# A change to a kernel

A Trainium2 kernel in raw Bass. Each change is traced through the code before it is run; then its result is given, and at the end why.

## The inputs

From the reference program:

~~~python
D_MODEL = 1024
BATCH = 1
SEQ = 256
DEPTH = 2
GRID_W = 64
CTX_LEN = 256
HEAD_DIM = 64
BLK = 128
WINDOW = 128
ROPE_THETA = 10000.0
EPS = 1e-6
NEG = -1e30
N_HEADS_A = 8
N_KV_A = 2
GROUP_A = N_HEADS_A // N_KV_A
N_HEADS_B = 8
N_KV_B = 2
GROUP_B = N_HEADS_B // N_KV_B
QA_W = N_HEADS_A * HEAD_DIM
KVA_W = N_KV_A * HEAD_DIM
QB_W = N_HEADS_B * HEAD_DIM
KVB_W = N_KV_B * HEAD_DIM
IN_AB = QA_W + 2 * KVA_W + QB_W + 2 * KVB_W
AB_SPLITS = (QA_W, QA_W + KVA_W, QA_W + 2 * KVA_W, QA_W + 2 * KVA_W + QB_W, QA_W + 2 * KVA_W + QB_W + KVB_W)
MIX_AB = QA_W + QB_W
N_HEADS_C = 8
DV_C = 2 * HEAD_DIM
IN_C = 3 * N_HEADS_C * DV_C
MIX_C = N_HEADS_C * DV_C
N_GROUPS = 4
EXPERTS_PER_GROUP = 8
N_EXPERTS = N_GROUPS * EXPERTS_PER_GROUP
TOP_K = 2
D_EXPERT = 512
N_EVEN = (DEPTH + 1) // 2
N_ODD = DEPTH // 2
NSA_HEADS = 8
NSA_KV_GROUPS = 2
NSA_HEAD_DIM = 64
NSA_BRANCHES = 3
CMP_BLOCK = 32
CMP_STRIDE = 16
CMP_HIDDEN = 256
SEL_BLOCK = 64
N_SELECT = 16
N_LOCAL = 2
MLA_HEADS = 8
def setup_inputs(seed=0):
    out = dict(first_inputs(seed))
    for name, value in second_inputs(seed + 1).items():
        if name != "x":
            out[name + "_2"] = value
    return out
def setup_inputs(seed=0):
    import zlib
    import numpy as np
    out = dict(_drawn_inputs(seed))
    spreads = {}
    factors = {'norm_mix': 3.235,
     'qn_a': 8.0,
     'kn_a': 8.0,
     'sink_a': 8.0,
     'qn_b': 8.0,
     'kn_b': 8.0,
     'qn_c': 6.568,
     'kn_c': 6.87,
     'lam_c': 2.722,
     'b_group': 5.61,
     'b_expert': 8.0,
     'cmp_pos_k_2': 7.8,
     'mla_q_norm_2': 8.0,
     'mla_kv_norm_2': 3.194,
     'nsa_out_norm_2': 4.353,
     'mla_out_norm_2': 4.192,
     'mlp_norm_2': 2.843}
    for name, (base, spread) in spreads.items():
        noise = np.random.default_rng([zlib.crc32(name.encode()), seed]).standard_normal(out[name].shape)
        drawn = base * np.exp(spread * noise) if base else spread * noise
        out[name] = __import__('jax').numpy.asarray(drawn.astype(out[name].dtype))
    for name, factor in factors.items():
        out[name] = (out[name] * factor).astype(out[name].dtype)
    return out
~~~

## The kernel

This version passes the check below. Parts that the changes do not touch are left out, as marked.

~~~python
from contextlib import ExitStack, contextmanager
import numpy as np
import concourse.bass as bass
from concourse import mybir
P = 128
D = 1024
KB = D // P
DEPTH = 2
SEQ = 256
CTX = 256
TOK = SEQ + CTX
HD = 64
# ... lines 13 to 20 left out
SCALE = HD ** -0.5
MLA_D = 96
MLA_SCALE = MLA_D ** -0.5
# ... lines 24 to 43 left out
EXPERT_LAPS = [(PAIRS - 1 - n) // 2 for n in LEAD_PAIRS]
# ... lines 45 to 63 left out
    at, out = 0, {}
    for name, width in spec:
# ... lines 66 to 68 left out
def constants():
    c = {}
    part = np.arange(P)
# ... lines 72 to 77 left out
    rows, cols = np.repeat(np.arange(4, dtype=np.float32), 64), np.tile(np.arange(64, dtype=np.float32), 4)
# ... lines 79 to 89 left out
    keep = np.concatenate([(end[None] <= q[t][:, None]) for t in range(2)], 1)
# ... lines 91 to 106 left out
        self.places, self.at, self.count, self.user = EARLY_PLACES, 0, 0, {}
    def resize(self, size):
        self.places, self.at = list(range(size)), 0
    def take(self):
        slot = self.places[self.at % len(self.places)]
        before = self.user.get(slot)
# ... lines 113 to 117 left out
    def __init__(self, sem, unit=1):
        self.sem, self.unit, self.n, self.laps = sem, unit, 0, []
# ... lines 120 to 127 left out
    def next(self, more=1):
        self.n += more
        return self.value()
# ... lines 131 to 142 left out
def build(nc, t):
# ... lines 144 to 148 left out
    with ctx:
        def sb(name, shape, dt=f32):
            return ctx.enter_context(nc.sbuf_tensor(name, shape, dt))
        def sem(name):
            return ctx.enter_context(nc.semaphore(name))
# ... lines 154 to 156 left out
        hT = sb("hT", [P, KB, TOK])
        hX = hT[:, 0:4, :].rearrange("p a (b n) -> p (a b) n", n=SEQ)
        gate = sb("gate", [P, 2, 2, D])
        rows = sb("rows", [P, 4, D])
        arena = sb("arena", [P, 18432])
        psum = ctx.enter_context(nc.psum_tensor("psum", [P, 8, 512], f32))
        def pa(name, at=0, width=None):
            o, w = par_at[name]
            return par[:, o + at:o + at + (width or w - at)]
        def co(name, at=0, width=None):
            o, w = con_at[name]
            return con[:, o + at:o + at + (width or w - at)]
# ... lines 169 to 187 left out
        sumsq = sb("sumsq", [P, 3, 8])
# ... lines 189 to 191 left out
        nbias, psums, esink, rden, mx = (sb(n, [P, 4, 8]) for n in ("nbias", "psums", "esink", "rden", "mx"))
# ... lines 193 to 198 left out
        probs = arena[:, 12288:14336].rearrange("p (b n) -> p b n", b=2)
        probsT = arena[:, 14336:16384].rearrange("p (b n) -> p b n", b=2)
# ... lines 201 to 207 left out
        oA = rows
# ... lines 209 to 251 left out
        PR = arena[:, 0:2 * IN2].rearrange("p (t n) -> p t n", t=2)
# ... lines 253 to 258 left out
        vBD = arena[:, 9152:9664].rearrange("p (h n) -> p h n", h=8)
# ... lines 260 to 272 left out
        gs = spare[:, 3392:3440].rearrange("p (t n) -> p t n", t=2)
# ... lines 274 to 280 left out
        G_ATTN, G_Q, G_KV, G_MIX, G_MLP = 0, 16, 20, 22, 38
# ... lines 282 to 299 left out
        params_in, consts_in, x_in, out_done = (sem(n) for n in ("params_in", "consts_in", "x_in", "out_done"))
        first_in = sem("first_in")
        zeroed = sem("zeroed")
        loaded = [sem(f"loaded{i}") for i in range(23)]
        used = sem("used")
        mm_v, v_free = sem("mm_v"), sem("v_free")
        mm_a, a_free = sem("mm_a"), sem("a_free")
        v_step, a_step, p_step = sem("v_step"), sem("a_step"), sem("p_step")
        c_ready, mod_row = sem("c_ready"), sem("mod_row")
        x_tile = sem("x_tile")
        x_ready, ss_ready, rs_done, xn_ready, gain_ready = (sem(n) for n in ("x_ready", "ss_ready", "rs_done", "xn_ready", "gain_ready"))
        hs_ready, hs_done, rows_ready = sem("hs_ready"), sem("hs_done"), sem("rows_ready")
        att_s, att_m, att_e, att_t, att_tv, att_ta, att_pv, att_o = (
            sem(n) for n in ("att_s", "att_m", "att_e", "att_t", "att_tv", "att_ta", "att_pv", "att_o"))
        ab_scored, ab_biased, ab_exp, ab_inverse, ab_spread, ab_copied, ab_turned, ab_tv, ab_ta, ab_pv, ab_out = (
            sem("ab_" + n) for n in ("scored", "biased", "exp", "inverse", "spread", "copied", "turned", "tv", "ta", "pv", "out"))
        c_scored, c_biased, c_exp, c_mixed, c_turned, c_ta, c_pv, c_out = (
            sem("c_" + n) for n in ("scored", "biased", "exp", "mixed", "turned", "ta", "pv", "out"))
# ... lines 318 to 323 stand in the diff
        x_fetched = [sem(f"x_fetched{b}") for b in range(2)]
        c_normed, c_squared, c_rooted, c_last = (sem("c_" + n) for n in ("normed", "squared", "rooted", "last"))
        value_product, value_sum, value_copied, value_made = (sem("value_" + n) for n in ("product", "sum", "copied", "made"))
        hrow_ready = sem("hrow_ready")
        x_half, route_ready, columns_stored, columns_in = sem("x_half"), sem("route_ready"), sem("columns_stored"), sem("columns_in")
        gate_columns, gate_turned, gate_taken, gate_stored = (
            sem("gate_" + n) for n in ("columns", "turned", "taken", "stored"))
        gate_in = [sem(f"gate_in{w}") for w in range(2)]
        kv_turned = sem("kv_turned")
        half_in, half_ready, half_used, relu_done, sums_ready = (sem(n) for n in ("half_in", "half_ready", "half_used", "relu_done", "sums_ready"))
        o_turned, o_taken, mix_ready, mix_done = (sem(n) for n in ("o_turned", "o_taken", "mix_ready", "mix_done"))
        rounds_ready = sem("rounds_ready")
        late = [{n: sem(f"late_{n}{l}") for n in ("loaded", "free", "product", "v", "a", "step", "round", "added")} for l in range(2)]
# ... lines 337 to 346 left out
        def steps_ab():
            out = []
            for tile in (2, 3, 0, 1):
                nk = 512 if tile >= 2 else 256
                wide = 512 // nk
                for kind in range(2):
                    for j in range(4 // wide):
                        out.append(dict(tile=tile, nk=nk, wide=wide, kind=kind, pair=j * wide, kv=2 * kind + j * wide // 2,
                                        first=j == 0, last=j == 4 // wide - 1, unit=len(out), head=2 * j * wide))
# ... lines 356 to 361 left out
        AB_WIDE = sum(g["nk"] == 512 for g in AB_STEPS)
        ADDS = [[(2, 0), (3, 0), (2, 1), (3, 1), (0, 0), (1, 0), (0, 1), (1, 1)], [(0, 0), (1, 0), (0, 1), (1, 1)]]
        C_STEPS = [(tile, h) for tile in range(2) for h in range(8)]
        def groups_2():
            out = []
            for m in (0, 1):
                nk = P * (m + 1)
                def half(x, h):
                    return x[64 * (h % 2):64 * (h % 2) + 64]
                q = [half(qT2, h)[:, h // 2, P * m:P * m + P] for h in range(8)]
# ... lines 372 to 378 stand in the diff
                        hs = list(range(h0, h0 + 1024 // nk))[:8]
                        g = dict(nk=nk, heads=hs, mask=(P * m, co("causal")), sink=None, dv=HD)
                        if kind != "mla":
# ... lines 382 to 395 stand in the diff
              dict(norm=[(0, 2, 1), (4, 4, 2)], v=(128, 128, 0), q=(256, 2, 4), k=(0, 0)),
              dict(norm=[(0, 4, 2), (4, 2, 3)], v=(384, 128, 128), q=(0, 2, 6), k=(256, 2))]
        def turn_bank(l, j):
            return 4 if j == 3 else 2 * ((11 * l + 9 + j // 2) % 2) + j % 2
        def score_at(g, u):
            half = len(g["heads"]) // 2
            return 512 * (u // half) + g["nk"] * (u % half) if g.get("parted") else g["nk"] * u
        def width(g):
            return g["nk"] * len(g["heads"])
# ... lines 405 to 408 left out
        def _(pool):
# ... lines 410 to 415 left out
            ss, hs, step = Tally(ss_ready), Tally(hs_ready), Tally(p_step)
# ... lines 417 to 421 left out
            def rsqrt_rows(nt):
                pool.wait_ge(ss_ready, ss.next())
                rsqrt(rstd[:, 0, 0:nt], sumsq[:, 0, 0:nt], D).then_inc(rs_done, 1)
            def rsqrt_half(r):
                pool.wait_ge(ss_ready, ss.next())
                rsqrt(rstd[:, 0, 2 * r:2 * r + 2], sumsq[:, 0, 2 * r:2 * r + 2], D).then_inc(rs_done, 1)
            def rsqrt_heads(jobs, n, width=8):
                for j in range(jobs):
                    pool.wait_ge(hs_ready, hs.next())
                    b = 1 + (hs.n - 1) % 2
                    rsqrt(rstd[:, b, 0:width], sumsq[:, b, 0:width], n).then_inc(hs_done, 1)
# ... lines 433 to 436 left out
            def mixes(l):
                for m in range(2):
                    pool.wait_ge(mix_ready, 2 * l + m + 1)
# ... lines 440 to 445 stand in the diff
                pool.wait_ge(c_out, 4 * q + 4)
# ... lines 447 to 492 left out
            rsqrt_heads(2 * 2 + 2 * 4, HD)
# ... lines 494 to 498 left out
            for l in range(DEPTH):
                rsqrt_rows(2)
# ... lines 501 to 506 stand in the diff
                pool.wait_ge(ss_ready, ss.next())
                rsqrt(rstd[:, 0, m:m + 1], sumsq[:, 0, m:m + 1], D).then_inc(rs_done, 1)
        @block.scalar
        def _(act):
# ... lines 511 to 518 left out
            def so_far(sem):
                return own.setdefault(sem.name, Tally(sem)).next()
# ... lines 521 to 565 left out
            def norm(n, which, tiles):
                act.wait_ge(gain_ready, n + 1)
                for r in (1, 0)[2 - len(tiles) // 2:]:
                    cols = slice(SEQ * (len(tiles) // 2 - 1 - r), SEQ * (len(tiles) // 2 - r))
                    for k in (2, 6):
# ... lines 571 to 573 left out
                        for j in range(2):
                            inst = act.activation(dst[:, k + j, cols], bank[:, SEQ * j:SEQ * j + SEQ], ACT.Identity,
                                                  bias=modT[n // 2][:, 24 * which + k + j, r:r + 1], scale=gain[:, which, k + j, r:r + 1])
                        inst.then_inc(a_free, 1)
                        act.wait_ge(a_free, so_far(a_free))
            def norm2(g):
                for m in range(2):
                    act.wait_ge(mm_a, jobs.next())
                    bank = next_bank()
                    for j in range(4):
                        inst = act.activation(hT[:, 4 + j, P * m:P * m + P], bank[:, P * j:P * j + P], ACT.Copy, scale=g2[:, g + 4 + j:g + 5 + j])
# ... lines 585 to 596 stand in the diff
                    act.wait_ge(mm_a, jobs.next())
                    bank = next_bank()
                    for b in range(3):
                        g = G_Q + 2 * l + b if b < 2 else G_KV + l
                        inst = act.activation(cqT[:, b, P * m:P * m + P], bank[:, P * b:P * b + P], ACT.Copy, scale=g2[:, g:g + 1])
                    inst.then_inc(a_free, 1)
                def query_T(m):
                    act.wait_ge(mm_a, jobs.next())
                    act.activation(qT2[:, :, P * m:P * m + P], next_bank().rearrange("p (h n) -> p h n", h=4), ACT.Copy).then_inc(a_free, 1)
                def up_T(dst, m):
                    for j in range(2):
                        act.wait_ge(mm_a, jobs.next())
                        bank = next_bank()
                        act.activation(dst[0:MLA_D, 4 * j:4 * j + 4, P * m:P * m + P],
                                       bank[0:MLA_D, :].rearrange("p (h n) -> p h n", h=4), ACT.Copy).then_inc(a_free, 1)
                def keys_T(which, m):
                    act.wait_ge(mm_a, jobs.next())
                    act.activation(kSD[:, which, :, P * m:P * m + P], next_bank()[:, 0:256].rearrange("p (g n) -> p g n", g=2), ACT.Copy).then_inc(a_free, 1)
# ... lines 615 to 666 left out
            def heads_c():
                for c in range(4):
                    for tile in range(4) if c >= 2 else (2, 3):
# ... lines 670 to 673 left out
                        if c < 2:
                            cols = slice(P * (tile - 2), P * (tile - 2) + P)
                            act.activation(qC[:, 4 * c:4 * c + 4, cols], bank, ACT.Copy).then_inc(a_free, 1)
                            act.wait_ge(a_free, so_far(a_free))
                        else:
                            act.activation(kT[:, 4 * c - 8:4 * c - 4, P * tile:P * tile + P], bank, ACT.Copy).then_inc(a_free, 1)
                            act.wait_ge(a_free, so_far(a_free))
            def values_c():
# ... lines 682 to 688 stand in the diff
                    s = psum[:, 2 * (b % 2):2 * (b % 2) + 2, :].rearrange("p a n -> p (a n)")
                    if g["sink"] is not None:
                        act.activation(esink[:, b, 0:heads], mx[:, b, 0:heads], ACT.Exp)
                    for u in range(heads):
                        at = score_at(g, u)
                        inst = act.activation(probs[:, b % 2, nk * u:nk * u + nk], s[:, at:at + nk], ACT.Exp,
                                              bias=nbias[:, b, u:u + 1], scale=g["scale"], accum_out=psums[:, b, u:u + 1])
# ... lines 696 to 701 stand in the diff
                        act.activation(probsT[:, (turned.n - 1) % 2, 512:1024], psum[:, 5, :], ACT.Copy).then_inc(att_ta, 1)
                        act.wait_ge(att_ta, so_far(att_ta))
# ... lines 704 to 711 stand in the diff
                    act.wait_ge(ab_biased, n + 1)
                    nk, heads = g["nk"], 2 * g["wide"]
                    s = flat(2 * (n % 2))
                    if not g["kind"]:
                        act.activation(esink[:, b, 0:heads], mx[:, b, 0:heads], ACT.Exp)
                    for u in range(heads):
                        inst = act.activation(probs_ab[b][:, nk * u:nk * u + nk], s[:, nk * u:nk * u + nk], ACT.Exp,
                                              bias=nbias[:, b, u:u + 1], accum_out=psums[:, b, u:u + 1])
                    inst.then_inc(ab_exp, 1)
                def evac(n):
                    if AB_STEPS[n]["nk"] == 512:
                        act.wait_ge(ab_turned, n + 1)
                        act.activation(probsT[:, n % 2, 512:1024], psum[:, 5, :], ACT.Copy).then_inc(ab_ta, 1)
# ... lines 725 to 741 left out
            def attention_c():
                def exps(n):
                    b = n % 4
                    act.wait_ge(c_biased, n + 1)
                    for u in range(2):
                        inst = act.activation(probs_c[b][:, 512 * u:512 * u + 512], psum[:, 2 * (n % 2) + u, :], ACT.Exp,
                                              bias=nbias[:, b, u:u + 1], accum_out=psums[:, b, u:u + 1])
                    inst.then_inc(c_exp, 1)
# ... lines 750 to 768 left out
            def outputs_T(nt, gains=None):
                for k in range(1, KB, 2):
                    act.wait_ge(mm_a, jobs.next())
                    bank = next_bank()
                    scale = 1.0 if gains is None else gains[:, 0:1]
# ... lines 774 to 906 left out
            chunks.n += 4
            moe(1)
# ... lines 909 to 915 stand in the diff
                mlp()
                chunks.n += 32
            final_squares()
        @block.vector
        def _(dve):
            jobs, chunks = Tally(mm_v), Tally(used)
            heads_done, norms_done = Tally(hs_done), Tally(rs_done)
            scored, expd, turned, valued = Tally(att_s), Tally(att_e), Tally(att_t), Tally(att_pv)
# ... lines 924 to 926 left out
            def so_far(sem):
                return own.setdefault(sem.name, Tally(sem)).next()
# ... lines 929 to 943 left out
                dve.tensor_scalar(nsink[:, :], pa("sink"), -1.0, None, ALU.mult)
# ... lines 945 to 1050 left out
            def heads_ab():
                for j in range(12):
# ... lines 1053 to 1063 left out
                    keep = None
                    if b["v"]:
                        s0, w, d0 = b["v"]
                        keep = (vA[:, tile, d0:d0 + w], s0)
# ... lines 1068 to 1135 left out
            def attention(l, groups):
                def maxima(g):
                    dve.wait_ge(att_s, scored.next())
                    b, nk, heads = (scored.n - 1) % 4, g["nk"], len(g["heads"])
# ... lines 1140 to 1146 left out
                    if g["mask"]:
                        at, m = g["mask"]
                        w = m.shape[-1]
                        if g.get("parted"):
                            part = s[:, :, :, at:at + w]
                            m = m[:, None, None, :].to_broadcast([P, 2, heads // 2, w])
                        else:
                            part = s[:, :, at:at + w]
                            m = m[:, None, :].to_broadcast([P, heads, w])
                        dve.tensor_tensor(part, part, m, ALU.add).then_inc(v_step, 1)
# ... lines 1157 to 1159 left out
                    if g["sink"] is None:
                        dve.tensor_scalar(nbias[:, b, 0:heads], mx[:, b, 0:heads], -g["scale"], None, ALU.mult).then_inc(att_m, 1)
                        dve.wait_ge(att_m, so_far(att_m))
                    else:
                        h = g["sink"]
                        dve.scalar_tensor_tensor(nbias[:, b, 0:heads], mx[:, b, 0:heads], -g["scale"], nsink[:, h:h + heads], ALU.mult, ALU.min).then_inc(v_step, 1)
# ... lines 1166 to 1168 left out
                def evac(g):
                    dve.wait_ge(att_t, turned.next())
# ... lines 1171 to 1223 stand in the diff
                    dve.wait_ge(ab_scored, n + 1)
                    nk, heads = g["nk"], 2 * g["wide"]
                    s = flat(2 * (n % 2)).rearrange("p (u n) -> p u n", u=heads)
                    if g["kind"]:
                        dve.tensor_reduce(nbias[:, b, 0:heads], s, AX, ALU.max, negate=True).then_inc(ab_biased, 1)
                        return
                    if g["tile"] >= 2:
                        at = P if g["tile"] == 2 else 0
                        part = s[:, :, CTX + at:CTX + at + P]
                        m = co("window", at=SEQ * (g["tile"] - 2) + at, width=P)
                        dve.tensor_tensor(part, part, m[:, None, :].to_broadcast([P, heads, P]), ALU.add).then_inc(v_step, 1)
                        dve.wait_ge(v_step, so_far(v_step))
                    dve.tensor_reduce(mx[:, b, 0:heads], s, AX, ALU.max, negate=True).then_inc(v_step, 1)
                    dve.wait_ge(v_step, so_far(v_step))
                    sink = nsink[:, g["head"]:g["head"] + heads].rearrange("p (t s) -> p s t", s=2)
                    top, bias = (x[:, b, 0:heads].rearrange("p (s t) -> p s t", s=2) for x in (mx, nbias))
                    dve.tensor_tensor(bias, top, sink, ALU.min).then_inc(v_step, 1)
                    dve.wait_ge(v_step, so_far(v_step))
                    dve.tensor_tensor(top, bias, sink, ALU.subtract).then_inc(ab_biased, 1)
                def inverse(n):
# ... lines 1244 to 1246 left out
                    den = psums[:, b, 0:heads]
# ... lines 1248 to 1259 left out
                def finish(g):
                    dve.wait_ge(ab_copied, g["unit"] + 1)
                    dve.wait_ge(ab_pv, g["unit"] + 1)
                    cols = slice(P * g["tile"], P * g["tile"] + P)
                    dve.tensor_tensor(hT[:, 4 * g["kind"]:4 * g["kind"] + 4, cols], psum[:, 6, :].rearrange("p (k n) -> p k n", k=4),
                                      inv_rows.rearrange("p (k n) -> p k n", k=4), ALU.mult).then_inc(ab_out, 1)
# ... lines 1266 to 1278 left out
            def attention_c():
                def maxima(n):
                    dve.wait_ge(c_scored, n + 1)
                    s = flat(2 * (n % 2)).rearrange("p (u n) -> p u n", u=2)
                    dve.tensor_reduce(nbias[:, n % 4, 0:2], s, AX, ALU.max, negate=True).then_inc(c_biased, 1)
# ... lines 1284 to 1293 left out
                last = len(C_STEPS)
# ... lines 1295 to 1517 left out
            def moe(l):
# ... lines 1519 to 1653 left out
                add_pair(ADDS[l], last=True)
                dve.memset(mark[:, 0:1], 0.0).then_inc(x_ready, 1)
                dve.wait_ge(x_ready, so_far(x_ready))
            def scaled_T(dst, bank, g):
                return dve.tensor_tensor(dst, bank.rearrange("p (k n) -> p k n", k=4), g2[:, g:g + 4, None].to_broadcast([P, 4, P]), ALU.mult)
            def row_T(m, g):
                dve.wait_ge(mm_v, jobs.next())
                scaled_T(hT[:, 0:4, P * m:P * m + P], next_bank(), g).then_inc(v_free, 1)
# ... lines 1662 to 1668 stand in the diff
                dve.wait_ge(mix_done, 2 * l + 2)
                for h in range(2):
# ... lines 1671 to 1695 left out
            def project2(l):
# ... lines 1697 to 1717 left out
                def latent(m):
                    kept(m, LATENT)
                    q, kv, kr = (PR[:, m, at:at + n] for at, n in ((CQ2, 256), (CKV2, P), (KR2, 32)))
# ... lines 1721 to 1735 left out
                def query_up(m):
# ... lines 1737 to 1743 left out
                    part = q.rearrange("p (h n) -> p h n", h=8)[:, :, HD:MLA_D]
# ... lines 1745 to 1753 left out
                def kv_up(m):
                    k = k_rows[m].rearrange("p (h n) -> p h n", h=8)
                    for j in range(2):
                        kv = taken(m and j, 1).rearrange("p (h n) -> p h n", h=4)
# ... lines 1758 to 1794 left out
            def compress():
# ... lines 1796 to 1804 left out
                dve.wait_ge(v_free, so_far(v_free))
                dve.wait_ge(mm_v, jobs.next())
# ... lines 1807 to 1814 stand in the diff
                    inst.then_inc(v_step, 1)
                    dve.wait_ge(v_step, so_far(v_step))
# ... lines 1817 to 1940 left out
        def _(pe):
# ... lines 1942 to 1946 left out
            expd, tv, ta = Tally(att_e), Tally(att_tv), Tally(att_ta)
# ... lines 1948 to 2038 left out
            def raw_T(m, c):
# ... lines 2040 to 2043 left out
                def turn():
                    pe.wait_ge(*((x_tile, 9 + m) if c else (x_half, m + 1)))
                    pe.wait_ge(free, need)
                    for k in range(4):
                        inst = transpose(bank[:, P * k:P * k + P], X[:, 2 + m, 512 * c + P * k:512 * c + P * k + P])
                    inst.then_inc(mm_v if c else mm_a, 1)
                return turn
            def columns512(w, m, last, tokens=hT, meanwhile=None):
                turn = raw_T(*meanwhile) if meanwhile else None
# ... lines 2053 to 2061 left out
            def value_products():
# ... lines 2063 to 2071 left out
                def first(p, banks):
# ... lines 2073 to 2099 left out
            def heads(blocks, tiles_of, turn, modulate=False, context_behind=None, behind=None):
# ... lines 2101 to 2126 left out
                if behind:
                    first, rest = behind()
# ... lines 2129 to 2161 left out
                    inst = transpose(bank[:, P * j:P * j + P], R[b][:, P * j:P * j + P])
                inst.then_inc(mm_a, 1)
# ... lines 2164 to 2174 stand in the diff
                    if h:
                        pe.wait_ge(o_taken, 4 * l + 4)
                    for m in range(2):
                        for c in range(2):
                            pe.wait_ge(v_free, v_done.value(back=3))
                            bank = v_bank()
                            for i in range(4):
                                inst = pe.matmul(bank, hT[:, 4 * h + i, P * m:P * m + P], w[c][:, i, :], start=i == 0, stop=i == 3)
                            inst.then_inc(used if m else mm_v, 1)
# ... lines 2184 to 2189 stand in the diff
                pe.wait_ge(a_free, a_done.value())
                base = att_n[0]
                att_n[0] += len(groups)
                def scores(n):
                    g = groups[n]
                    if base + n >= 2:
                        pe.wait_ge(att_e, base + n - 1)
                    s = psum[:, 2 * ((base + n) % 2):2 * ((base + n) % 2) + 2, :].rearrange("p a n -> p (a n)")
                    order = range(len(g["scores"]))
                    if g.get("parted"):
                        order = [u for pair in zip(order[:len(order) // 2], order[len(order) // 2:]) for u in pair]
                    for u in order:
                        q, k = g["scores"][u]
                        at = score_at(g, u)
# ... lines 2204 to 2210 stand in the diff
                    p = probs[:, (base + n) % 2, :]
                    for b in range(width(groups[n]) // P):
                        inst = transpose(psum[:, 4 + b // 4, P * (b % 4):P * (b % 4) + P], p[:, P * b:P * b + P])
                    inst.then_inc(att_t, 1)
                def values(n):
# ... lines 2216 to 2243 stand in the diff
                pe.wait_ge(a_free, a_done.value())
                def half(x, s):
                    return x[64 * s:64 * s + 64]
                def scores(n):
                    g = AB_STEPS[n]
                    nk, cols = g["nk"], slice(P * g["tile"], P * g["tile"] + P)
                    if n >= 2:
                        pe.wait_ge(ab_exp, n - 1)
                    for t in range(g["wide"]):
                        for s in range(2):
                            inst = pe.matmul(psum[:, 2 * (n % 2) + s, nk * t:nk * t + nk], half(qT, s)[:, 4 * g["kind"] + g["pair"] + t, cols],
                                             half(kD, s)[:, g["kv"], 0:nk], start=True, stop=True)
                    inst.then_inc(ab_scored, 1)
# ... lines 2257 to 2269 left out
                def turn(n):
                    pe.wait_ge(ab_exp, n + 1)
                    if n:
                        evacuated(n)
                    p = probs_ab[n % 4]
                    for b in range(8):
                        inst = transpose(psum[:, 4 + b // 4, P * (b % 4):P * (b % 4) + P], p[:, P * b:P * b + P])
                    inst.then_inc(ab_turned, 1)
                def values(n):
# ... lines 2279 to 2283 left out
                    pT = probsT[:, n % 2, :].rearrange("p (s t b n) -> p s t b n", s=2, t=wide, b=blocks)
# ... lines 2285 to 2302 left out
            def attention_c():
                pe.wait_ge(value_made, 7)
                pe.wait_ge(a_free, a_done.value())
                def scores(n):
                    tile, h = C_STEPS[n]
                    if n >= 2:
                        pe.wait_ge(c_exp, n - 1)
                    for s in range(2):
                        x = slice(64 * s, 64 * s + 64)
                        inst = pe.matmul(psum[:, 2 * (n % 2) + s, :], qC[x, h, P * tile:P * tile + P], kT[x, h, :], start=True, stop=True)
                    inst.then_inc(c_scored, 1)
                def turn(n):
                    pe.wait_ge(c_mixed, n + 1)
                    if n >= 2:
                        pe.wait_ge(c_ta, n - 1)
                    for b in range(4):
                        inst = transpose(psum[:, 4 + n % 2, P * b:P * b + P], probs_c[n % 4][:, P * b:P * b + P])
                    inst.then_inc(c_turned, 1)
# ... lines 2321 to 2340 left out
            def output(tiles):
# ... lines 2342 to 2429 left out
            def moe(l):
# ... lines 2431 to 2439 left out
                if l:
# ... lines 2441 to 2444 left out
                    def part(m, c):
# ... lines 2446 to 2584 left out
            def turn(parts):
                pe.wait_ge(rows_ready, rws.next())
                for part in parts:
                    pe.wait_ge(a_free, a_done.value(back=3))
                    bank = a_bank()
                    for j, x in enumerate(part):
                        inst = transpose(bank[0:x.shape[-1], P * j:P * j + P], x)
                    inst.then_inc(mm_a, 1)
# ... lines 2593 to 2691 left out
            def mlp(l):
# ... lines 2693 to 2714 left out
                for c in range(8):
                    lower, upper = (x.rearrange("p (k n) -> p k n", k=2) for x in weights(2))
                    for j in range(2):
# ... lines 2718 to 2730 left out
                        if i < 15:
# ... lines 2732 to 2737 left out
                            p4 = product("p4", a22, t4, 4)
# ... lines 2739 to 2791 left out
        def _(sp):
# ... lines 2793 to 2812 left out
            def experts(l):
                def part(pair, j):
# ... lines 2815 to 2976 left out
    heads = np.concatenate([g[n][0] for n in ("qn_a", "kn_a", "qn_b", "kn_b", "qn_c", "kn_c")])
# ... lines 2978 to 3010 left out
~~~

## The check

Each version is built for the chip and then run in the instruction-level simulator with its race detector on. The run must end, and the outputs must be finite and agree with the reference within bounds. A version can fail by a data race, a semaphore race, a deadlock, NaN or inf, wrong values, a read of memory that it has not written, or a refusal by the build. The simulator fills memory that was never written with NaN and refuses most reads of bytes that still belong to an earlier tile.

## Change 1, to the kernel above

~~~diff
--- before.py
+++ after.py
@@ -318,6 +318,7 @@
         routed, exp_ready, chosen, pick_ready, sil_ready = (
             sem(n) for n in ("routed", "exp_ready", "chosen", "pick_ready", "sil_ready"))
         final_in, c_in = sem("final_in"), sem("c_in")
+        att_w, att_p, nsa_summed, nsa_squared, mix_sums = (sem(n) for n in ("att_w", "att_p", "nsa_summed", "nsa_squared", "mix_sums"))
         blanked, x_zeroed, x_placed, x_scattered, x_turned = (sem(n) for n in ("blanked", "x_zeroed", "x_placed", "x_scattered", "x_turned"))
         h_stored, table_in, slots_ready = sem("h_stored"), sem("table_in"), sem("slots_ready")
         first_gathered, second_ready = sem("first_gathered"), sem("second_ready")
@@ -372,7 +373,7 @@
                 parted = [0, 2, 4, 6, 1, 3, 5, 7]
                 out.append(dict(nk=16, heads=parted, mask=(0, co("cmp_add", at=16 * m, width=16)), sink=None, dv=HD, scale=SCALE,
                                 scores=[(q[h], half(kC, h)[:, h // 4, :]) for h in parted], pv_all=vBD, parted=True,
-                                gate=(m, 0), keep=co("cmp_keep", at=16 * m, width=1), out=oA[:, m, 0:512], first=True))
+                                gate=(m, 0), keep=co("cmp_keep", at=16 * m, width=1), kv=None))
                 for kind in ("sel", "win", "mla"):
                     w = 0 if kind == "sel" else 1
                     for h0 in range(0, 8, 1024 // nk):
@@ -382,14 +383,14 @@
                             hs = hs[0::2] + hs[1::2]
                             g.update(heads=hs, parted=True)
                         if kind == "mla":
-                            g.update(scale=MLA_SCALE, out=oA[:, m, 512 + HD * h0:512 + HD * (hs[-1] + 1)],
+                            g.update(scale=MLA_SCALE, at=HD * h0, out=oA[:, m, 512 + HD * h0:512 + HD * (hs[-1] + 1)],
                                      scores=[(qM[0:MLA_D, h, P * m:P * m + P], kM[0:MLA_D, h, 0:nk]) for h in hs],
                                      pv=[[VM[:, b, HD * h:HD * h + HD] for b in range(m + 1)] for h in hs])
                         else:
                             v0 = VW2 if w else VS2
-                            g.update(scale=SCALE, out=oA[:, m, HD * h0:HD * (h0 + len(hs))], gate=(m, 1 + w), first=False,
+                            g.update(scale=SCALE, gate=(m, 1 + w), kv=sorted({h // 4 for h in hs}),
                                      scores=[(q[h], half(kSD, h)[:, w, h // 4, 0:nk]) for h in hs],
-                                     pv=[[PR[:, b, v0 + HD * (h // 4):v0 + HD * (h // 4) + HD] for b in range(m + 1)] for h in hs])
+                                     v=[[PR[:, b, v0 + HD * kv:v0 + HD * kv + HD] for b in range(m + 1)] for kv in range(2)])
                         out.append(g)
             return out
         AB = [dict(norm=[(0, 8, 0)], v=None, q=(0, 4, 0), k=None),
@@ -440,6 +441,13 @@
                     rsqrt(rstd[:, 1 + m, 0:2], sumsq[:, 1 + m, 0:2], 512).then_inc(mix_done, 1)
             def latents():
                 rsqrt_heads(2, 256, 2)
+            def weighted(l):
+                weighed = [(n, g) for n, g in enumerate(groups_2()) if "gate" in g]
+                for i, (n, g) in enumerate(weighed):
+                    pool.wait_ge(att_w, len(weighed) * l + i + 1)
+                    b, heads, nk = (11 * l + n) % 4, len(g["heads"]), g["nk"]
+                    p = probs[:, b % 2, 0:heads * nk].rearrange("p (u n) -> p u n", u=heads)
+                    pool.tensor_tensor(p, p, rden[:, b, 0:heads, None].to_broadcast([P, heads, nk]), ALU.mult).then_inc(att_p, 1)
             def norm_four(q):
                 o = oA[:, q // 2, 512 * (q % 2):512 * (q % 2) + 512]
                 heads = o.rearrange("p (h n) -> p h n", h=4)
@@ -501,6 +509,7 @@
                 if not l:
                     pads2()
                 latents()
+                weighted(l)
                 mixes(l)
                 rsqrt_rows(2)
             for m in range(2):
@@ -585,12 +594,15 @@
                     inst.then_inc(a_free, 1)
                 squares([2, 3])
                 own[a_free.name].n += 2
+            def nsa_squares(l, m):
+                act.wait_ge(o_taken, 4 * l + m + 1)
+                act.activation(rows[:, m, 0:512], psum[:, 6, :], ACT.Square).then_inc(nsa_squared, 1)
             def mix_squares(l):
+                act.wait_ge(mix_sums, l + 1)
+                act.activation(sumsq[:, 1:3, 0], psum[:, 5, 0:2], ACT.Copy)
                 for m in range(2):
-                    for h in range(2):
-                        act.wait_ge(att_o, 11 * l + (4, 4, 9, 11)[2 * m + h])
-                        inst = act.activation(arena[:, 16384 + 1024 * m + 512 * h:16896 + 1024 * m + 512 * h], oA[:, m, 512 * h:512 * h + 512], ACT.Square, accum_out=sumsq[:, 1 + m, h:h + 1])
-                    inst.then_inc(mix_ready, 1)
+                    act.wait_ge(att_o, 3 * l + (1, 3)[m])
+                    act.activation(arena[:, 16384 + 1024 * m:16896 + 1024 * m], oA[:, m, 512:1024], ACT.Square, accum_out=sumsq[:, 1 + m, 1:2]).then_inc(mix_ready, 1)
             def project2(l):
                 act.wait_ge(zeroed, 2)
                 def latent_T(m):
@@ -682,7 +694,7 @@
                 for p in range(2):
                     act.wait_ge(value_product, 7 * p + 1)
                     act.activation(value_m1[p], psum[:, VALUE_BANKS[p][0], :], ACT.Copy).then_inc(value_copied, 1)
-            def attention(groups):
+            def attention(l, groups):
                 def exps(g):
                     act.wait_ge(att_m, exps_in.next())
                     b, nk, heads = (exps_in.n - 1) % 4, g["nk"], len(g["heads"])
@@ -696,6 +708,7 @@
                     inst.then_inc(att_e, 1)
                     act.wait_ge(att_e, so_far(att_e))
                 exps(groups[0])
+                exps(groups[1])
                 for n in range(len(groups)):
                     act.wait_ge(att_t, turned.next())
                     if width(groups[n]) == 1024:
@@ -704,8 +717,10 @@
                     else:
                         act.activation(mark[:, 1:2], par[:, 0:1], ACT.Copy).then_inc(att_ta, 1)
                         act.wait_ge(att_ta, so_far(att_ta))
-                    if n + 1 < len(groups):
-                        exps(groups[n + 1])
+                    if n + 2 < len(groups):
+                        exps(groups[n + 2])
+                    if n in (3, 9):
+                        nsa_squares(l, n // 9)
             def attention_ab():
                 def exps(n):
                     g, b = AB_STEPS[n], n % 4
@@ -909,7 +924,7 @@
             for l in range(DEPTH):
                 norm2(G_ATTN + KB * l)
                 project2(l)
-                attention(groups_2())
+                attention(l, groups_2())
                 mix_squares(l)
                 chunks.n += 4
                 norm2(G_MLP + KB * l)
@@ -1171,53 +1186,53 @@
                     w = min(512, width(g))
                     dve.tensor_copy(probsT[:, (turned.n - 1) % 2, 0:w], psum[:, 4, 0:w]).then_inc(att_tv, 1)
                     dve.wait_ge(att_tv, so_far(att_tv))
-                def output(g):
-                    dve.wait_ge(att_pv, valued.next())
-                    dve.wait_ge(att_e, expd.next())
-                    b, heads, dv = (valued.n - 1) % 4, len(g["heads"]), g["dv"]
-                    den = psums[:, b, 0:heads]
-                    if g["sink"] is not None:
-                        dve.tensor_tensor(den, den, esink[:, b, 0:heads], ALU.add).then_inc(v_step, 1)
-                        dve.wait_ge(v_step, so_far(v_step))
-                    dve.reciprocal(rden[:, b, 0:heads], den).then_inc(v_step, 1)
+                def weigh(n):
+                    g = groups[n]
+                    b, heads = (11 * l + n) % 4, len(g["heads"])
+                    dve.wait_ge(att_e, 11 * l + n + 1)
+                    r = rden[:, b, 0:heads]
+                    dve.reciprocal(r, psums[:, b, 0:heads]).then_inc(v_step, 1)
                     dve.wait_ge(v_step, so_far(v_step))
-                    o = psum[:, 6 + b % 2, 0:heads * dv].rearrange("p (u n) -> p u n", u=heads)
-                    r = rden[:, b, 0:heads]
                     if "keep" in g:
                         dve.tensor_scalar(r, r, g["keep"], None, ALU.mult).then_inc(v_step, 1)
                         dve.wait_ge(v_step, so_far(v_step))
-                    if "gate" in g:
-                        m, branch = g["gate"]
-                        h = g["heads"][0]
-                        chosen_gates = gs[:, m, 3 * h:3 * (h + heads)].rearrange("p (t s b) -> p s t b", s=2, b=3)[:, :, :, branch]
-                        dve.tensor_tensor(r.rearrange("p (s t) -> p s t", s=2), r.rearrange("p (s t) -> p s t", s=2), chosen_gates, ALU.mult).then_inc(v_step, 1)
-                        dve.wait_ge(v_step, so_far(v_step))
-                    if "gate" in g and not g["first"]:
-                        part = rows[:, 3, 0:heads * dv].rearrange("p (u n) -> p u n", u=heads)
-                        dve.tensor_tensor(part, o, r[:, :, None].to_broadcast([P, heads, dv]), ALU.mult).then_inc(v_step, 1)
-                        dve.wait_ge(v_step, so_far(v_step))
-                        out = g["out"].rearrange("p (t s n) -> p s t n", s=2, n=dv)
-                        dve.tensor_tensor(out, out, rows[:, 3, 0:heads * dv].rearrange("p (s t n) -> p s t n", s=2, n=dv), ALU.add).then_inc(att_o, 1)
-                        dve.wait_ge(att_o, so_far(att_o))
-                    elif g.get("parted"):
-                        dve.tensor_tensor(g["out"].rearrange("p (t s n) -> p s t n", s=2, n=dv), o.rearrange("p (s t) n -> p s t n", s=2),
-                                     rden[:, b, 0:heads].rearrange("p (s t) -> p s t", s=2)[:, :, :, None].to_broadcast([P, 2, heads // 2, dv]), ALU.mult).then_inc(att_o, 1)
-                        dve.wait_ge(att_o, so_far(att_o))
-                    else:
-                        dve.tensor_tensor(g["out"].rearrange("p (u n) -> p u n", u=heads), o,
-                                     rden[:, b, 0:heads, None].to_broadcast([P, heads, dv]), ALU.mult).then_inc(att_o, 1)
-                        dve.wait_ge(att_o, so_far(att_o))
+                    m, branch = g["gate"]
+                    h = min(g["heads"])
+                    chosen_gates = gs[:, m, 3 * h:3 * (h + heads)].rearrange("p (t s b) -> p s t b", s=2, b=3)[:, :, :, branch]
+                    dve.tensor_tensor(r.rearrange("p (s t) -> p s t", s=2), r.rearrange("p (s t) -> p s t", s=2), chosen_gates, ALU.mult).then_inc(att_w, 1)
+                    dve.wait_ge(att_w, so_far(att_w))
+                def output(n):
+                    g = groups[n]
+                    dve.wait_ge(att_pv, valued.next())
+                    dve.wait_ge(att_e, 11 * l + n + 1)
+                    b, heads = (11 * l + n) % 4, len(g["heads"])
+                    dve.reciprocal(rden[:, b, 0:heads], psums[:, b, 0:heads]).then_inc(v_step, 1)
+                    dve.wait_ge(v_step, so_far(v_step))
+                    o = psum[:, 7, g["at"]:g["at"] + HD * heads].rearrange("p (u n) -> p u n", u=heads)
+                    dve.tensor_tensor(g["out"].rearrange("p (u n) -> p u n", u=heads), o,
+                                 rden[:, b, 0:heads, None].to_broadcast([P, heads, HD]), ALU.mult).then_inc(att_o, 1)
+                    dve.wait_ge(att_o, so_far(att_o))
+                def summed_T(m):
+                    dve.wait_ge(nsa_summed, 2 * l + m + 1)
+                    scaled_T(hT[:, 0:4, P * m:P * m + P], psum[:, 6, :], G_MIX + KB * l).then_inc(o_taken, 1)
+                def finish(n):
+                    if "gate" not in groups[n]:
+                        output(n)
+                    elif n in (2, 8):
+                        summed_T(n // 8)
                 maxima(groups[0])
+                maxima(groups[1])
                 for n in range(len(groups)):
-                    if n + 1 < len(groups):
-                        maxima(groups[n + 1])
+                    if "gate" in groups[n]:
+                        weigh(n)
+                    if n + 2 < len(groups):
+                        maxima(groups[n + 2])
                     evac(groups[n])
                     if n + 1 == len(groups):
-                        for j in range(3):
-                            output_T(l, j)
+                        output_T(l, 1)
                     if n:
-                        output(groups[n - 1])
-                output(groups[-1])
+                        finish(n - 1)
+                finish(len(groups) - 1)
             def attention_ab():
                 def maxima(n):
                     g, b = AB_STEPS[n], n % 4
@@ -1662,7 +1677,7 @@
                 dve.wait_ge(v_free, so_far(v_free))
             def output_T(l, j):
                 m, h = j // 2, j % 2
-                dve.wait_ge(o_turned, 4 * l + j + 1)
+                dve.wait_ge(o_turned, 2 * l + m + 1)
                 scaled_T(hT[:, 4 * h:4 * h + 4, P * m:P * m + P], psum[:, turn_bank(l, j), :], G_MIX + KB * l + 4 * h).then_inc(o_taken, 1)
             def mixed_output(l):
                 output_T(l, 3)
@@ -1807,8 +1822,8 @@
                 bank = next_bank()
                 kc = bank[:, 0:30].rearrange("p (g i) -> p g i", g=2)
                 dve.tensor_copy(kC[:, :, 0:15], kc)
-                dve.tensor_tensor(vBD, bank[:, None, 64:128].to_broadcast([P, 8, HD]),
-                                  co("block_diag")[:, :, None].to_broadcast([P, 8, HD]), ALU.mult).then_inc(v_free, 1)
+                dve.tensor_tensor(vBD.rearrange("p (t s) n -> p s t n", s=2), bank[:, None, None, 64:128].to_broadcast([P, 2, 4, HD]),
+                                  co("block_diag").rearrange("p (s t) -> p s t", s=2)[:, :, :, None].to_broadcast([P, 2, 4, HD]), ALU.mult).then_inc(v_free, 1)
                 dve.wait_ge(v_free, so_far(v_free))
             def mlp(l):
                 def step(inst):
@@ -2164,11 +2179,16 @@
             att_n = [0]
             def output_T(l, j):
                 m, h = j // 2, j % 2
-                pe.wait_ge(att_o, 11 * l + (4, 4, 9, 11)[j])
+                pe.wait_ge(att_o, 3 * l + (1, 3)[m])
                 for i in range(4):
                     inst = transpose(psum[:, turn_bank(l, j), P * i:P * i + P], oA[:, m, P * (4 * h + i):P * (4 * h + i) + P])
                 inst.then_inc(o_turned, 1)
             def mixed_output(l):
+                pe.wait_ge(nsa_squared, 2 * l + 2)
+                for m in range(2):
+                    for i in range(4):
+                        inst = pe.matmul(psum[:, 5, m:m + 1], rows[:, m, P * i:P * i + P], co("ones", width=1), start=i == 0, stop=i == 3)
+                inst.then_inc(mix_sums, 1)
                 pe.wait_ge(o_taken, 4 * l + 3)
                 for h in range(2):
                     w = [x.rearrange("p (k n) -> p k n", k=4) for x in weights(2)]
@@ -2184,6 +2204,7 @@
                             if (h, m, c) == (0, 0, 0):
                                 output_T(l, 3)
                             if h and m:
+                                pe.wait_ge(mix_ready, 2 * l + 2)
                                 row_T(c)
             def attention(l, groups):
                 pe.wait_ge(v_free, v_done.value())
@@ -2204,7 +2225,10 @@
                         inst = pe.matmul(s[:, at:at + g["nk"]], q, k, start=True, stop=True)
                     inst.then_inc(att_s, 1)
                 def turn(n):
-                    pe.wait_ge(att_e, base + n + 1)
+                    if "gate" in groups[n]:
+                        pe.wait_ge(att_p, 8 * l + sum("gate" in g for g in groups[:n]) + 1)
+                    else:
+                        pe.wait_ge(att_e, base + n + 1)
                     if base + n:
                         pe.wait_ge(att_tv, base + n)
                         pe.wait_ge(att_ta, base + n)
@@ -2216,28 +2240,44 @@
                     g = groups[n]
                     pe.wait_ge(att_tv, base + n + 1)
                     pe.wait_ge(att_ta, base + n + 1)
-                    if base + n >= 2:
-                        pe.wait_ge(att_o, base + n - 1)
-                    pT, dv, b = probsT[:, (base + n) % 2, :], g["dv"], 0
-                    o = psum[:, 6 + (base + n) % 2, :]
-                    if "pv_all" in g:
-                        inst = pe.matmul(o, pT[:, 0:P], g["pv_all"].rearrange("p h n -> p (h n)"), start=True, stop=True)
-                    for u, vs in enumerate(g.get("pv", [])):
-                        for m, vb in enumerate(vs):
-                            inst = pe.matmul(o[:, dv * u:dv * u + dv], pT[:, P * b:P * b + P], vb, start=m == 0, stop=m == len(vs) - 1)
-                            b += 1
-                    inst.then_inc(att_pv, 1)
+                    pT = probsT[:, (base + n) % 2, :]
+                    if "gate" not in g:
+                        if n > 8:
+                            pe.wait_ge(att_o, 3 * l + 1)
+                        o, b = psum[:, 7, g["at"]:], 0
+                        for u, vs in enumerate(g["pv"]):
+                            for m, vb in enumerate(vs):
+                                inst = pe.matmul(o[:, HD * u:HD * u + HD], pT[:, P * b:P * b + P], vb, start=m == 0, stop=m == len(vs) - 1)
+                                b += 1
+                        inst.then_inc(att_pv, 1)
+                        return
+                    o = psum[:, 6, :]
+                    if g["kv"] is None:
+                        if n:
+                            pe.wait_ge(nsa_squared, 2 * l + 1)
+                        v = g["pv_all"].rearrange("p h n -> p (h n)")
+                        for t in range(4):
+                            pe.matmul(o[:, P * t:P * t + P], v[:, P * t:P * t + P], pT[:, 0:P], start=t == 0, stop=False)
+                        return
+                    nb, last = g["nk"] // P, n in (2, 8)
+                    p4 = pT.rearrange("p (s t b n) -> p s t b n", s=2, b=nb, n=P)
+                    for i, kv in enumerate(g["kv"]):
+                        for b in range(nb):
+                            for s in range(2):
+                                inst = pe.matmul(o[64 * s:64 * s + 64, 256 * kv:256 * kv + 256], g["v"][kv][b], p4[:, s, 2 * i:2 * i + 2, b, :],
+                                                 start=False, stop=last and b == nb - 1 and kv == 1)
+                    if last:
+                        inst.then_inc(nsa_summed, 1)
                 scores(0)
+                scores(1)
                 for n in range(len(groups)):
-                    if n + 1 < len(groups):
-                        scores(n + 1)
+                    if n + 2 < len(groups):
+                        scores(n + 2)
+                    if n + 1 == len(groups):
+                        output_T(l, 1)
+                    turn(n)
                     if n:
                         values(n - 1)
-                    if n + 1 == len(groups):
-                        output_T(l, 0)
-                        output_T(l, 1)
-                    turn(n)
-                output_T(l, 2)
                 values(len(groups) - 1)
             def attention_ab():
                 pe.wait_ge(v_free, v_done.value())
~~~

### Trace

1. Hunks in order.
- New semaphores att_w, att_p, nsa_summed, nsa_squared, mix_sums.
- groups_2: cmp group gets kv=None; mla gets `at`; sel/win get `kv`, `v`, lose `out`.
- Pool `weighted`: waits att_w, scales probs[b%2] in place by rden[b], increments att_p; called between latents() and mixes(l).
- ACT `nsa_squares`: waits o_taken, squares bank 6 into rows[:, m, 0:512]; mix_squares copies psum[:,5,0:2] into sumsq.
- ACT attention runs exps two groups ahead; nsa_squares at n=3, 9.
- DVE: weigh, output (bank 7), summed_T (bank 6 to hT, o_taken), maxima two ahead.
- DVE output_T waits o_turned 2l+m+1.
- vBD written in head order.
- PE output_T waits att_o 3l+(1,3)[m]; mixed_output sums rows into bank 5; row_T waits mix_ready.
- PE turn waits att_p; values accumulate in bank 6 or write bank 7; scores two ahead.

2. Groups. m=0 (nk=128): 0 cmp, 1 sel, 2 win, 3 mla. m=1 (nk=256, four heads each): 4 cmp, 5-6 sel, 7-8 win, 9-10 mla. Total 11; gated 8; mla 3 (n=3, 9, 10). The constants 8l, 3l, `n in (2, 8)` agree.

3. Orders, l=0. PE: scores0, scores1, then per n: scores(n+2) (waits att_e n+1), turn(n), values(n-1). ACT: exps0, exps1, then per n: wait att_t n+1, copy, exps(n+2). DVE: maxima0, maxima1, then per n: weigh(n), maxima(n+2), evac(n), finish(n-1).
Does the first trip cycle? scores2 needs att_e 1 from exps0, which needs att_m 1. weigh0 needs att_e 1, gives att_w 1; pool gives att_p 1; turn0 gives att_t 1. maxima2 needs att_s 3, issued before turn0. exps2 needs att_m 3, from maxima2, before evac0. scores3 needs att_e 2 from exps1. No cycle.

4. probs reuse. exps(n+2) writes probs[n%2] after `act.wait_ge(att_t, turned.next())` at n+1, so turn(n) finished, and turn(n) waited att_p for the pool. For mla groups turn waits att_e n+1. The att_p value for n=4: three gated groups before, so 4; the pool's i=3 is n=4. For n=8: 0,1,2,4,5,6,7 give 8, the eighth increment. Matches. The pool waits att_w, raised after `dve.wait_ge(att_e, ...)`, so exps(n) is complete.

5. Four-slot statistics. rden[n%4] read by the pool for n is rewritten by weigh(n+4) or output(n+4); DVE passed evac(n), which waits att_t n+1, behind att_p. psums[n%4] read in output(3) (DVE trip 4) is rewritten by exps(7), which waits att_m from maxima(7) in DVE trip 5, after `wait_ge(att_o, so_far)`. psums read by weigh(n) is rewritten by exps(n+4), behind maxima(n+4), a later DVE trip. Across layers the index 11l+n equals the tallies.

6. Bank 6 within a layer. values(0) starts with `start=t == 0`. The Trainium skill, PSUM, states that first_mm clears the bits of the whole bank on the quadrants written and later matmuls overwrite where the bit is clear. t=0 writes 128 partitions, t=1..3 overwrite their columns, sel and win add. values(2) raises nsa_summed 1. summed_T(0) is finish(2), DVE trip 3, raising o_taken 1. nsa_squares(0,0) in ACT trip 3 waits o_taken 1, so DVE and ACT never read bank 6 together. values(4) waits nsa_squared 1. Cycle check: ACT trip 3 does exps(5) first, needing maxima(5), DVE trip 3 before finish(2); values(2) is in PE trip 3 after turn(3) and needs att_tv 3, att_ta 3 from trip 2. All reachable. For m=1: values(8) in PE trip 9, summed_T(1) in DVE trip 9 gives o_taken 2, ACT n=9 waits 2.

7. Bank 6 across layers. values(0) at l=1 has no wait, but PE passed `pe.wait_ge(nsa_squared, 2 * l + 2)` in mixed_output(0), which follows both reads.

8. o_taken count: summed_T(0)=1, summed_T(1)=2, output_T(l,1)=3, output_T(l,3)=4. mixed_output waits 4l+3 for hT[0:4] of both tiles and 4l+4 for hT[4:8]. Four per layer as before. o_turned: two per layer, waits 2l+1 and 2l+2.

9. Bank 7. values(3) writes at 0; output(3) reads in DVE trip 4, att_o 1; values(9) waits `att_o, 3 * l + 1`. values(9) writes columns 0:256 in PE trip 10 and raises att_pv 2. values(10) follows directly on PE, writing columns 256:512 of bank 7, waiting att_tv 11, att_ta 11 and only att_o 1. DVE trip 10: evac(10) raises att_tv 11, then output_T(l,1), then finish(9)=output(9), which reads psum[:,7,0:256] after att_pv 2. Does anything order values(10) against output(9)? values(10) needs only evac(10), which precedes output(9); output(9) does not wait att_pv 3 (valued counts 1, 2, 3 over groups 3, 9, 10). Nothing orders them. Before the change the two groups used banks 6 and 7 alternately. The bytes are disjoint, but the bank and all four quadrants are shared; the Trainium skill, PSUM, says a TensorE write and a VectorE read on one bank and quadrant collide even at disjoint columns. Both start right after evac(10), so the overlap is near certain: a PSUM bank conflict.

10. output_T(l,1) on PE, trip 10. turn_bank(0,1): 2*(9%2)+1=3; group 9's scores hold banks 2-3. The only printed wait is att_o 1. Previously values(9) came first. Now the last PE waits are turn(9) in trip 9, `att_e, base + n + 1` = 10, so exps(9) has finished. For l=1: 2*(20%2)+1=1; base+9=20 uses banks 0-1, same wait. Closed.

11. Bank 5 in mixed_output. The sum matmuls wait nsa_squared 2, raised in ACT trip 9; ACT's copy of bank 5 in trip 10 raises att_ta 11, which values(10) awaited earlier on PE. Closed. ACT reads psum[:,5,0:2] after mix_sums. m=1's start clears bits only; column 0 keeps its data. The bank list of v_bank is left out; the added mix_ready wait guards row_T. `co("ones")` is defined, if at all, in lines left out.

12. sumsq copy. It has no increment of its own; mix_ready comes from the following Square on the in-order ACT queue, writing column 1, disjoint from column 0. The pool reads after mix_ready. rows[:, m, 0:512] is written by ACT before PE reads it, via nsa_squared.

13. Legality and layout. The pool touches only SBUF probs and rden. Outputs at partitions 64s are 0 or 64. p4 for nk=128: t=4, slice 2i:2i+2 gives two heads of kv i and parity s, 256 columns, landing in blocks 2kv, 2kv+1; head 2t+s sits at partitions 64s of block t, as in cmp. For nk=256, t=2, i=0, kv=h0/4. `stop` for n=8 has kv==1, set for both s. hT[:,0:4] receives gains; rstd is applied later from the sums.

14. Weighing. No deadlock appears, counts agree, layouts are consistent. The one unordered pair is step 9: values(10) writing bank 7 while output(9) reads it, in layer 0 already, on every schedule lacking an ordering edge. If the detector tracked bytes only, the version could pass. The forecast is a data race as a PSUM bank conflict.

Verdict before the run: it fails with a data race (chance of passing: 25 in 100).

### Result

The version failed with a data race.

~~~text
PsumBankConflict: PSUM bank conflict (core 0): DVE READ(psum) and the earlier PE WRITE(psum) both use PSUM bank 7, partitions 0-31, and nothing orders them: the earlier instruction is PE instruction #4164 and engine DVE is only synchronized with PE instructions through #4156.
Prior Instruction I-10291 :  PE Matmult out=[dt.float32@psum_set+4032:[[4096, 128], [1, 64]]] in=[dt.float32@gate_set+3008:[[4096, 128], [1, 64]], dt.float32@arena_set+15232:[[18432, 128], [1, 128]]] start_tensor_calc=False stop_tensor_calc=True tile_size=(128, 128) tile_position=(0, 0)  update:S[att_pv]++1
Current Instruction I-4783 : DVE TensorTensor wait:S[v_step]>=451 out=[dt.float32@rows_set+1536:[[4096, 128], [1, 256]]] in=[dt.float32@psum_set+3584:[[4096, 128], [1, 256]], dt.float32@rden_set+8:[[32, 128], [1, 4], [0, 64]]] op=AluOpType.mult  update:S[att_o]++1
~~~

## Trying a fix

Step 9 found this: #4164 is the last matmul of values(10), columns 448:512 of bank 7; the DVE read is output(9), columns 0:256. The shared wait att_o 3l+1 covers only output(3). values(10) must await att_o 3l+2; output(9) needs only values(9), so no cycle.

~~~diff
--- before.py
+++ after.py
@@ -2244,5 +2244,5 @@
                     if "gate" not in g:
                         if n > 8:
-                            pe.wait_ge(att_o, 3 * l + 1)
+                            pe.wait_ge(att_o, 3 * l + n - 8)
                         o, b = psum[:, 7, g["at"]:], 0
                         for u, vs in enumerate(g["pv"]):
~~~

The patched wait is 3l+1 for group 9 and 3l+2 for group 10, so output(9) ends its read of bank 7 before values(10) writes there. PE has already issued output_T(l, 1), turn(10) and values(9), all that DVE needs to reach output(9), so no deadlock arises. The remaining risk is a later fault hidden so far: bank 5 in mixed_output, the early write of hT, or layer 1, which partly rest on left-out lines. Chance of passing: 77 in 100.

The patched version passed the check.

The run confirms that making `values(10)` wait for `att_o` 3l+2 ends the bank 7 conflict without a deadlock, and that nothing the check sees was hidden behind it; the patched version was not run on a chip. The patch cures the fault. It gives up the overlap of `values(10)` with `output(9)`. A wait in `output(9)` for `att_pv` 3l+3 would also order the pair, but was not tried. The try's "output(9) needs only values(9)" leaves out waits: `output(9)` also waits for the exponentials of group 9, and DVE reaches it behind `evac(10)` and `output_T(l, 1)`. None of these waits for `values(10)`, so the patch closes no cycle.

## Why change 1 failed

The deciding rule comes from the Trainium skill, PSUM: two engines must be kept apart per bank and quadrant, even at disjoint columns. On a chip an overlap raises a collision error and can give wrong reads (not run). Before the change, `psum[:, 6 + (base + n) % 2, :]` put layer 0's groups 9 and 10 in banks 7 and 6, and `values(n)` waited for `att_o` at `base + n - 1`, the output two groups earlier.

The trace in hindsight. Step 9 decided it and named the pair in the message.

Step 2, "m=1 (nk=256, four heads each): 4 cmp": this holds for groups 5 to 10, while group 4, like group 0, has `nk=16` and eight heads. Step 9, "values(10) needs only evac(10)": it also waits for `att_ta` 11 and `att_o` 1, as the same step says earlier. Step 9, "Both start right after evac(10)": DVE runs `output_T(l, 1)` and the reciprocal before the bank read. Step 10, "the last PE waits are turn(9)": `values(8)` follows with `att_tv` 9 and `att_ta` 9. Step 7, "values(0) at l=1 has no wait": it waits for `att_tv` 12 and `att_ta` 12, though for nothing on bank 6. Step 9's "the overlap is near certain" is not shown; what the message shows is the missing order. The findings on order stand.

The message settles step 14's doubt: the detector tracks PSUM by bank, not by bytes alone. Step 11 rested on left-out lines (`v_bank`, `co("ones")`); the patched version passes with them. Step 12 inferred completion of the sumsq Copy from ACT queue order; the patched version keeps it, which settles nothing about the chip. The passing run showed no second fault.

To carry over. When a change replaces alternating PSUM banks with column offsets inside one bank, check that each matmul into that bank is ordered against every VectorE or ScalarE read or write in the same quadrants of the bank, whichever group it belongs to. Disjoint columns of one bank and quadrant do not separate two engines.
